# A change to a kernel

A Trainium2 kernel in raw Bass. Each change is traced through the code before it is run; then its result is given, and at the end why.

## The inputs

From the reference program:

~~~python
D_MODEL = 1024
BATCH = 1
SEQ = 256
DEPTH = 1
N_META = 16
LEAD = 128
N_PAD = LEAD - N_META
M_HEADS = 4
M_HEAD_DIM = D_MODEL // M_HEADS
M_INNER = M_HEADS * M_HEAD_DIM
CONV_W = 4
CHUNK = 64
F_BIAS_LO = 3.0
F_BIAS_HI = 6.0
A_HEADS = 8
A_HEAD_DIM = D_MODEL // (2 * A_HEADS)
A_VDIM = 2 * A_HEAD_DIM
A_INNER = A_HEADS * A_VDIM
Q_BLOCK = 128
N_EXPERTS = 16
N_GROUPS = 4
EXPERTS_PER_GROUP = N_EXPERTS // N_GROUPS
TOP_K = 2
D_EXPERT = D_MODEL
DN_ALPHA = (2 * DEPTH) ** 0.25
DN_BETA = (8 * DEPTH) ** -0.25
LN_EPS = 1e-5
NEG = -1e30
SPLITS = (M_INNER, M_INNER, M_HEADS, M_HEADS, A_INNER, A_INNER, A_INNER, D_MODEL, D_MODEL)
D_IN = 7176
kernel_name = 'hybrid_mlstm_diffattn_groupmoe_block'
~~~

The reference program's inputs, by name, type and shape:

~~~text
x: float32 [1, 256, 1024]
meta_tokens: float32 [16, 1024]
ln_in_g: float32 [1024]
ln_in_b: float32 [1024]
w_in: float32 [1, 1024, 7176]
conv_w: float32 [1, 4, 1024]
conv_b: float32 [1, 1024]
wq_m: float32 [1, 4, 256, 256]
wk_m: float32 [1, 4, 256, 256]
wv_m: float32 [1, 4, 256, 256]
b_i: float32 [1, 4]
b_f: float32 [1, 4]
m_norm_g: float32 [1, 1024]
lam_q1: float32 [1, 64]
lam_k1: float32 [1, 64]
lam_q2: float32 [1, 64]
lam_k2: float32 [1, 64]
a_norm_g: float32 [1, 128]
w_branch_m: float32 [1, 1024, 1024]
w_branch_a: float32 [1, 1024, 1024]
w_out: float32 [1, 1024, 1024]
ln1_g: float32 [1, 1024]
ln1_b: float32 [1, 1024]
ln2_g: float32 [1, 1024]
ln2_b: float32 [1, 1024]
w_router: float32 [1024, 16]
router_bias: float32 [16]
w_gate_e: float32 [1, 16, 1024, 1024]
w_up_e: float32 [1, 16, 1024, 1024]
w_down_e: float32 [1, 16, 1024, 1024]
~~~

## The kernel

This version passes the check below. Parts that the changes do not touch are left out, as marked.

~~~python
import math
from contextlib import ExitStack
import concourse.bass as bass
from concourse import mybir
F32 = mybir.dt.float32
F32R = mybir.dt.float32r
I32 = mybir.dt.int32
BF16 = mybir.dt.bfloat16
ALU = mybir.AluOpType
ACT = mybir.ActivationFunctionType
AX = mybir.AxisListType
P = 128
D = 1024
KB = D // P
META = 16
T = 256
S = META + T
TT = T // P
# ... lines 19 to 22 left out
NE, NG, EPG = 16, 4, 4
# ... lines 24 to 31 left out
XM, OG, KA, QA, VA, GA, WM, GB, WA = range(9)
COLUMN = {XM: 0, OG: 1024, QA: 2056, KA: 3080, VA: 4104, GA: 5128, GB: 6152}
MATRICES = [XM, OG, "heads", KA, QA, VA, GA, WM, GB, WA, "out"]
PIECES = 2 * KB
NBUF = 4
OUT_BASE = PIECES * 9
# ... lines 38 to 53 left out
    def settle(self):
        self.eng.wait_ge(self.sem, self.base + self.n)
def build(ctx, nc, x, meta, ln_in_g, ln_in_b, w_in, conv_w, conv_b, wq, wk, wv, b_i, b_f, m_norm_g,
          lam_q1, lam_k1, lam_q2, lam_k2, a_norm_g, w_bm, w_ba, w_out, ln1_g, ln1_b, ln2_g, ln2_b,
# ... lines 58 to 68 left out
    raw = perm("raw", [P, 3, KB, D])
    split_area = top[0]
    whi = perm("whi", [P, NBUF, 4 * P], F32R)
    wlo = perm("wlo", [P, NBUF, 4 * P], F32R)
    ident = perm("ident", [P, P])
# ... lines 74 to 76 left out
    before = perm("before", [P, P])
# ... lines 78 to 113 left out
    hres = at("hres", [P, TT, D], 17408)
    F = 25600
    xt = at("xt", [P, 3, D], F)
    rows_in = at("rows_in", [P, 2, D], F + 12288)
# ... lines 118 to 139 left out
    hh = at("hh", [P, TT, D], F + 55616)
    va = at("va", [P, 3, D], F)
    qa = at("qa", [P, 2, KB, T], F + 12288)
    vat = at("vat", [P, KB, S], F + 28672)
    oall = at("oall", [P, TT, D], F + 28672)
# ... lines 145 to 158 left out
    h1 = at("h1", [P, TT, D], F)
    acc = at("acc", [P, TT, D], F + 8192)
    h1t = at("h1t", [P, KB, T], 0)
    lgt = at("lgt", [NE, T], F + 16384)
    rt = at("rt", [P, 16, TT * NE], F + 17408)
    gsb = at("gsb", [P, D], 9216)
    usb = at("usb", [P, D], 13312)
# ... lines 166 to 181 left out
    gate_x = at("gate_x", [P, KB, D], F + 31264)
    up_x = (at("up_x0", [P, 2, D], split_area + 8192 - work),
            at("up_x1", [P, 2, D], 0))
    zsb = at("zsb", [P, D], 17408)
# ... lines 186 to 189 left out
    rows1 = at("rows1", [P, 2, D], F + 23072)
    ps = nc.alloc_psum_tensor("ps", [P, 8, 512], F32)
# ... lines 192 to 195 left out
    s.x_in2 = nc.alloc_semaphore("x_in2")
    s.crow_in = nc.alloc_semaphore("crow_in")
    s.rows_in_in = nc.alloc_semaphore("rows_in_in")
    s.gb_in = nc.alloc_semaphore("gb_in")
    s.lam_in = nc.alloc_semaphore("lam_in")
    s.wif_in = nc.alloc_semaphore("wif_in")
# ... lines 202 to 208 stand in the diff
    s.consts = nc.alloc_semaphore("consts")
    s.dve = nc.alloc_semaphore("dve")
    s.act = nc.alloc_semaphore("act")
    s.pool = nc.alloc_semaphore("pool")
# ... lines 213 to 218 stand in the diff
    s.ht_t = nc.alloc_semaphore("ht_t")
    s.h_full = nc.alloc_semaphore("h_full")
    s.h_hi = nc.alloc_semaphore("h_hi")
    s.h_lo = nc.alloc_semaphore("h_lo")
    s.wif_split = nc.alloc_semaphore("wif_split")
    s.if_done = nc.alloc_semaphore("if_done")
    s.hi_ready = nc.alloc_semaphore("hi_ready")
    s.lo_ready = nc.alloc_semaphore("lo_ready")
    s.pieces_used = nc.alloc_semaphore("pieces_used")
# ... lines 228 to 274 left out
    s.ym_full = nc.alloc_semaphore("ym_full")
    s.ya_full = nc.alloc_semaphore("ya_full")
    s.merged_s = nc.alloc_semaphore("merged_s")
    s.mg_hi_s = nc.alloc_semaphore("mg_hi_s")
    s.mg_lo_s = nc.alloc_semaphore("mg_lo_s")
    s.resid_done = nc.alloc_semaphore("resid_done")
    s.var1 = nc.alloc_semaphore("var1")
# ... lines 282 to 287 stand in the diff
    s.h1t_dve = nc.alloc_semaphore("h1t_dve")
    s.logit_done = nc.alloc_semaphore("logit_done")
    s.logit_sb = nc.alloc_semaphore("logit_sb")
    s.logit_t = nc.alloc_semaphore("logit_t")
    s.router_exp = nc.alloc_semaphore("router_exp")
    s.exp_r = nc.alloc_semaphore("exp_r")
# ... lines 294 to 339 left out
    def _(sp):
        dram = {WM: w_bm[0], WA: w_ba[0], "out": w_out[0]}
        free = {KA: ("lo", 1), QA: ("lo", 2), VA: ("heads", 0), GA: ("lo", 3), WM: ("lo", 4),
                GB: ("lo", 5), WA: ("lo", 6), "out": ("lo", 7)}
        for j in range(3):
            src = meta if j == 0 else x[0, P * (j - 1):P * j, :]
            sp.dma_start(xt[0:src.shape[0], j, :], src).then_inc((s.x_in0, s.x_in1, s.x_in2)[j], 16)
        sp.wait_ge(s.x_in1, 16)
        for m, what in enumerate(MATRICES):
            if what == OG:
                sp.wait_ge(raw_in[0][0], 16)
                for j, v in enumerate((ln_in_g, ln_in_b)):
                    sp.dma_start(rows_in[:, j, :], v.partition_broadcast(P)).then_inc(s.rows_in_in, 16)
            if what == KA:
                sp.dma_start(wr[:], w_router.rearrange("(k p) e -> p k e", p=P)).then_inc(s.wr_in, 16)
                sp.dma_start(rbias[:], router_bias.partition_broadcast(P)).then_inc(s.rb_in, 16)
            if what == "heads":
                for j, w in enumerate((wq, wk, wv)):
# ... lines 358 to 360 left out
            if what in free:
                kind, done = free[what]
                if kind == "lo":
                    sp.wait_ge(s.lo_ready, PIECES * done)
                else:
                    sp.wait_ge(s.hp_done, 28)
            for q in range(4):
                if what == XM:
# ... lines 369 to 374 left out
                else:
                    src = rows_of(w_in[0, :, COLUMN[what]:COLUMN[what] + D], q)
                sp.dma_start(raw_quarter(m % 3, q), src).then_inc(raw_in[m % 3][q], 16)
        for j, (w, done) in enumerate(((w_gate, 8), (w_up, 9), (w_down, 10))):
            if j == 2:
                sp.wait_ge(s.mg_lo_s, KB)
                for q in range(4):
                    sp.dma_start(gate_x[:, 2 * q:2 * q + 2, :], rows_of(w_gate[0, 1], q)).then_inc(gate_x_in[q], 16)
# ... lines 383 to 389 stand in the diff
        def expert_rows(w, e, q):
            return w[0, bass.ds(e, 1), 256 * q:256 * q + 256, :].rearrange("e (j p) c -> p (e j) c", p=P)
        def last_block(e):
            return sp.value_load(blocks[0:1, 2, bass.ds(e, 1)], min_val=0, max_val=UNITS)
        def fetch_gate(e, odd):
            last = last_block(e - 2)
            for q in range(4):
                sp.wait_ge(s.gate_used, last * 4 + (q + 1))
                if odd:
# ... lines 399 to 401 left out
        def fetch_rest(e, odd):
            first = isinstance(e, int) and e == 1
            if not first:
                last = last_block(e - 2)
                for q in range(2):
                    sp.wait_ge(s.up_used, last * 4 + (q + 1))
                    if odd:
# ... lines 409 to 420 left out
        half = NE // 4 - 1
        with sp.Fori(0, half) as i:
# ... lines 423 to 426 left out
        with sp.Fori(half, NE // 2 - 2) as i:
# ... lines 428 to 439 left out
    def _(pool):
        own = Steps(pool, s.pool)
        for t, v in ((ident, 0.0), (late, 0.0), (ahead, 0.0), (before, 1.0), (sel, 0.0), (ones, 1.0),
# ... lines 443 to 456 left out
        own(pool.affine_select(out=ident[:], in_=ident[:], compare_op=ALU.not_equal, fill=1.0, base=0,
                               pattern=[[-1, P]], channel_multiplier=1))
        own(pool.affine_select(out=late[:], in_=late[:], compare_op=ALU.is_gt, fill=BIG, base=1,
                               pattern=[[1, P]], channel_multiplier=-1))
        own(pool.affine_select(out=ahead[:], in_=ahead[:], compare_op=ALU.is_gt, fill=-BIG, base=1,
                               pattern=[[-1, P]], channel_multiplier=1))
        own(pool.affine_select(out=before[:], in_=before[:], compare_op=ALU.is_gt, fill=0.0, base=0,
                               pattern=[[1, P]], channel_multiplier=-1))
        own(pool.affine_select(out=sel[:], in_=sel[:], compare_op=ALU.not_equal, fill=1.0, base=0,
                               pattern=[[-1, MH], [0, P]], channel_multiplier=1))
        own.settle()
        pool.drain().then_inc(s.consts, 1)
        pool.wait_ge(s.var_ready, 3)
# ... lines 470 to 482 stand in the diff
                pool.wait_ge(s.conv_sig, i * 2 + (j + 1))
                pool.tensor_tensor(xc[:, bass.ds(i * 2 + j, 1), :], xc[:, bass.ds(i * 2 + j, 1), :],
                                   csig[:, j:j + 1, :], ALU.mult).then_inc(s.xc_ready, 1)
        pool.wait_ge(s.if_done, 1)
        pool.wait_ge(s.xc_ready, KB + 2)
        pool.memset(vm[:, :, :, MD:MD + 1], 1.0).then_inc(s.vm_ones, 1)
# ... lines 489 to 497 left out
        pool.memset(qa[0:AD, 1, :, :], 0.0).then_inc(s.qa_zero, 1)
        pool.wait_ge(s.qa_zero, 2)
        pool.wait_ge(s.var8, 1)
        pool.tensor_tensor(rstd8[:], ve8[:], minus_half[:, 0:TT * MH], ALU.pow).then_inc(s.rstd8_ready, 1)
        pool.wait_ge(s.vara, 1)
        pool.tensor_tensor(rstda[:], vea[:], minus_half[:], ALU.pow).then_inc(s.rstda_ready, 1)
# ... lines 504 to 516 stand in the diff
        for t in range(TT):
            pool.wait_ge(s.fin_var, t + 1)
            pool.tensor_tensor(rstd[:, t:t + 1], ve[:, t:t + 1], minus_half[:, t:t + 1], ALU.pow).then_inc(s.fin_rstd, 1)
    @block.scalar
    def _(act):
        for r0, v in ((0, conv_w[0].rearrange("w (b c) -> (w b) c", c=P)), (32, conv_b[0].rearrange("(b c) -> b c", c=P)),
                      (40, ln_in_g.rearrange("(b c) -> b c", c=P)), (48, ln_in_b.rearrange("(b c) -> b c", c=P)),
                      (56, m_norm_g[0].rearrange("(b c) -> b c", c=P)), (64, a_norm_g),
                      (65, ln1_g[0].rearrange("(b c) -> b c", c=P)), (73, ln1_b[0].rearrange("(b c) -> b c", c=P))):
# ... lines 526 to 530 left out
        for j, v in enumerate((lam_q1, lam_q2, lam_k1, lam_k2)):
            act.dma_start(lamv[:, j, :], v[0].partition_broadcast(P)).then_inc(s.lam_in, 16)
        for k in range(KB):
            act.wait_ge(s.h_full, k + 1)
            act.copy(hi_h[:, k, :], hfull[:, k % 2, :]).then_inc(s.h_hi, 1)
        def split(section, blk, odd):
            for kh in range(2):
                if section == XM:
# ... lines 539 to 542 left out
                act.wait_ge(s.pieces_used, blk * 2 + (PIECES * section + kh + 1))
                b = 2 * odd + kh
                act.copy(whi[:, b, :].rearrange("p (k c) -> p k c", c=P), piece(section, blk, kh)).then_inc(s.hi_ready, 1)
        def evacuate(section, blk, odd):
            if section in (WM, WA):
                return
            act.wait_ge(s.pieces_used, blk * 2 + (PIECES * section + 2 + NBUF))
            src = ps[:, bank(section, odd), :]
            b1 = bass.ds(blk, 1)
            if section == XM:
                act.copy(xm[:, b1, CONV - 1:], src[:, 0:S].unsqueeze(1)).then_inc(evac[XM], 1)
            elif section == OG:
                act.activation(ot[:, b1, :], src[:, 0:T].unsqueeze(1), ACT.Sigmoid).then_inc(evac[OG], 1)
            elif section == KA:
                act.copy(ka[:, b1, :], src[:, 0:S].unsqueeze(1)).then_inc(evac[KA], 1)
            elif section == QA:
                act.mul(qa[0:AD, 0, b1, :], src[0:AD, 0:T].unsqueeze(1), AD ** -0.5)
                act.mul(qa[AD:P, 1, b1, :], src[AD:P, 0:T].unsqueeze(1), AD ** -0.5).then_inc(evac[QA], 1)
            elif section == VA:
                act.copy(vat[:, b1, :], src[:, 0:S].unsqueeze(1)).then_inc(evac[VA], 1)
            else:
                act.activation(sg[:, b1, :], src[:, 0:T].unsqueeze(1), ACT.Sigmoid).then_inc(evac[section], 1)
        def stream(section, following, extra=None):
            if section in (XM, OG, GA, GB, WA):
                for blk in range(KB - 2):
                    split(section, blk + 1, (blk + 1) % 2)
                    evacuate(section, blk, blk % 2)
                    if extra:
                        extra(blk, blk % 2)
            else:
                with act.Fori(0, KB // 2 - 1) as i:
                    for j in range(2):
                        split(section, i * 2 + (j + 1), (j + 1) % 2)
                        evacuate(section, i * 2 + j, j)
                        if extra:
                            extra(i * 2 + j, j)
            split(section, KB - 1, 1)
            evacuate(section, KB - 2, 0)
            if extra:
                extra(KB - 2, 0)
            if following == "out":
                split_out(0)
                split_out(1)
            elif following is not None:
                split(following, 0, 0)
            evacuate(section, KB - 1, 1)
            if extra:
                extra(KB - 1, 1)
        def split_out(n):
            if n % 4 == 0:
                act.wait_ge(raw_in[slot_of("out")][n // 4], 16 * lap_of("out"))
            act.wait_ge(s.pieces_used, OUT_BASE + n + 1)
            act.copy(whi[:, n % NBUF, :], out_piece(n)).then_inc(s.hi_ready, 1)
        def conv_sigmoid(behind, odd):
# ... lines 597 to 601 left out
            act.activation(csig[:, odd, :], xc[:, bass.ds(blk, 1), :], ACT.Sigmoid).then_inc(s.conv_sig, 1)
        split(XM, 0, 0)
        act.wait_ge(s.wif_in, 16)
        act.wait_ge(s.consts, 1)
        for narrow, wide in ((ident_b, ident), (late_b, late), (ahead_b, ahead)):
            act.copy(narrow[:], wide[:]).then_inc(s.masks_ready, 1)
        act.copy(wif_hi[:, :, 0:MH], wif[:, :, MH:2 * MH]).then_inc(s.wif_split, 1)
        act.copy(wif_hi[:, :, 32:32 + MH], wif[:, :, 0:MH]).then_inc(s.wif_split, 1)
# ... lines 610 to 616 stand in the diff
        for g in range(16):
            act.wait_ge(s.hp_done, g + 1)
            if g % 2 == 0:
                act.copy(qm[:, g // 2, :], ps[:, 4 + g % 4, 0:T]).then_inc(s.hp_act, 1)
            else:
                act.mul(km[:, g // 2, :], ps[:, 4 + g % 4, 0:S], MD ** -0.5).then_inc(s.hp_act, 1)
# ... lines 623 to 628 left out
        for g in range(16, 28):
# ... lines 630 to 632 left out
            act.copy(vm[0:n, st, h, 0:MD], ps[0:n, 4 + g % 4, 0:MD]).then_inc(s.hp_act, 1)
# ... lines 634 to 645 left out
        stream(KA, QA)
        act.wait_ge(s.qa_zero, 2)
        stream(QA, VA)
        stream(VA, None)
        for g in range(6):
            st, half = divmod(g, 2)
            n = STILES[st][1]
            act.wait_ge(s.va_t, g + 1)
            act.copy(va[0:n, st, 512 * half:512 * half + 512], ps[0:n, 4 + g % 4, :]).then_inc(s.va_ready, 1)
        def softmax_exp(h):
# ... lines 656 to 659 left out
            for t, (c0, n) in ((1, (144, S)), (0, (0, 144))):
                for half in range(2):
                    last = act.activation(ea[:, h % 2, half, c0:c0 + n], ps[:, 4 + 2 * (h % 2) + half, c0:c0 + n],
                                          ACT.Exp, bias=nmax[:, h % 2, t, half:half + 1],
                                          accum_out=rsum[:, h % 2, t, half:half + 1])
# ... lines 665 to 673 left out
        for h in range(AH):
# ... lines 675 to 681 left out
            act.copy(att[:], ps[:, 0, 0:3 * P]).then_inc(s.at_act, 1)
        split(GA, 0, 0)
        squares(AH - 1)
        def branch_hi(full, hi_sem, hi):
            def step(blk, odd):
                act.wait_ge(full, blk + 1)
                act.copy(hi[:, bass.ds(blk, 1), :], mtmp[:, odd:odd + 1, :]).then_inc(hi_sem, 1)
            return step
        stream(GA, WM, branch_hi(s.ym_full, s.ym_hi_s, ym_hi))
        stream(WM, GB)
        act.wait_ge(evac[WM], KB + 2)
        stream(GB, WA, branch_hi(s.ya_full, s.ya_hi_s, ya_hi))
        def merged_hi(ahead, odd):
            blk = ahead - 1
            if blk >= 0:
                act.wait_ge(s.merged_s, blk + 3)
                act.copy(mg_hi[:, blk, :], merged[:, blk, :]).then_inc(s.mg_hi_s, 1)
# ... lines 699 to 708 stand in the diff
            act.activation(h1t[:, k, :], turned1[:, k, :], ACT.Identity, bias=chan[:, C_L1B + k:C_L1B + k + 1],
                           scale=chan[:, C_L1G + k:C_L1G + k + 1]).then_inc(s.h1t_act, 1)
        act.activation(table_load[:], neglam[0:1, :], ACT.Exp)
        act.wait_ge(s.logit_done, 1)
        act.copy(lgt[:], ps[0:NE, 4, 0:T]).then_inc(s.logit_sb, 1)
        act.wait_ge(s.router_exp, 1)
# ... lines 715 to 722 stand in the diff
        act.wait_ge(s.units_ready, 1)
        count = act.value_load(total[:], min_val=NE, max_val=UNITS - 2)
        with act.Fori(0, count) as u:
            for half in range(2):
                act.wait_ge(s.gate_used, u * 4 + 4)
                act.copy(gsb[:, 512 * half:512 * half + 512], ps[:, half, :]).then_inc(s.gsb_ready, 1)
            for half in range(2):
                act.wait_ge(s.up_used, u * 4 + 4)
                act.copy(usb[:, 512 * half:512 * half + 512], ps[:, 2 + half, :]).then_inc(s.usb_ready, 1)
            act.wait_ge(s.gate_ready, u + 1)
            act.activation(gsig[:], gate[:], ACT.Sigmoid).then_inc(s.gsig_ready, 1)
            for half in range(2):
                act.wait_ge(s.down_used, u * 4 + 4)
                act.copy(zsb[:, 512 * half:512 * half + 512], ps[:, 6 + half, :]).then_inc(s.z_ready, 1)
    @block.vector
    def _(dve):
        own = Steps(dve, s.dve)
        for j, n in enumerate((META, P, P)):
            dve.wait_ge((s.x_in0, s.x_in1, s.x_in2)[j], 16)
            for c in range(2):
                own(dve.bn_stats(stats[0:n, j, c, :], xt[0:n, j, 512 * c:512 * c + 512]))
        own.settle()
        for j, n in enumerate((META, P, P)):
            own(dve.bn_aggr(mv[0:n, j, :], stats[0:n, j, :, :]))
        own.settle()
        for j, n in enumerate((META, P, P)):
            dve.tensor_scalar(ve[0:n, j:j + 1], mv[0:n, j, 1:2], EPS, None, ALU.add).then_inc(s.var_ready, 1)
        dve.wait_ge(s.rstd_ready, 2)
        for j, n in enumerate((META, P, P)):
            dve.tensor_scalar(xt[0:n, j, :], xt[0:n, j, :], mv[0:n, j, 0:1], rstd[0:n, j:j + 1],
                              ALU.subtract, ALU.mult).then_inc(s.xn_ready, 1)
# ... lines 754 to 761 left out
        for k in range(KB):
# ... lines 763 to 765 left out
            dve.tensor_scalar(hfull[:, k % 2, :], ps[:, k % 4, 0:S], chan[:, C_LNG + k:C_LNG + k + 1],
                              chan[:, C_LNB + k:C_LNB + k + 1], ALU.mult, ALU.add).then_inc(s.h_full, 1)
# ... lines 768 to 770 left out
        def split(section, blk, odd):
            for kh in range(2):
                b = 2 * odd + kh
                dve.wait_ge(s.hi_ready, blk * 2 + (PIECES * section + kh + 1))
# ... lines 775 to 777 left out
        def evacuate(section, blk, odd):
            if section not in (WM, WA):
                return
            dve.wait_ge(s.pieces_used, blk * 2 + (PIECES * section + 2 + NBUF))
            src = ps[:, bank(section, odd), 0:T].unsqueeze(1)
            b1 = bass.ds(blk, 1)
            if section == WM:
                dve.tensor_tensor(merged[:, b1, :], src, sg[:, b1, :], ALU.mult).then_inc(evac[WM], 1)
            else:
                dve.wait_ge(s.merged_s, blk + 1)
                dve.tensor_tensor(mtmp[:, odd:odd + 1, :], src, sg[:, b1, :], ALU.mult).then_inc(evac[WA], 1)
                dve.wait_ge(evac[WA], blk + 3)
                dve.tensor_tensor(merged[:, b1, :], mtmp[:, odd:odd + 1, :], merged[:, b1, :],
# ... lines 791 to 797 stand in the diff
                    extra(blk, blk % 2)
            else:
                with dve.Fori(0, KB // 2 - 1) as i:
                    own.base = i * (2 * per)
                    for j in range(2):
                        if ahead_of:
                            ahead_of(i * 2 + j, j)
                        split(section, i * 2 + (j + 1), (j + 1) % 2)
                        evacuate(section, i * 2 + j, j)
                        if extra:
                            extra(i * 2 + j, j)
                assert own.n == n0 + 2 * per
                own.base = 0
                own.n = n0 + (KB - 2) * per
            if ahead_of:
                ahead_of(KB - 2, 0)
            split(section, KB - 1, 1)
            evacuate(section, KB - 2, 0)
            if extra:
                extra(KB - 2, 0)
            if ahead_of:
                ahead_of(KB - 1, 1)
            if following == "out":
                split_out(0)
                split_out(1)
            elif following is not None:
                split(following, 0, 0)
            evacuate(section, KB - 1, 1)
            if extra:
                extra(KB - 1, 1)
        def split_out(n):
            dve.wait_ge(s.hi_ready, OUT_BASE + n + 1)
            dve.tensor_tensor(wlo[:, n % NBUF, :], out_piece(n), whi[:, n % NBUF, :].bitcast(F32),
                              ALU.subtract).then_inc(s.lo_ready, 1)
        def conv(last_blk, odd):
            if not odd:
                return
            pair = [last_blk - 1 if isinstance(last_blk, int) else dve.snap(last_blk - 1), last_blk]
            for blk in pair:
                own(dve.tensor_scalar(xc[:, bass.ds(blk, 1), :], xm[:, bass.ds(blk, 1), 0:S], c_conv(0, blk),
                                      chan[:, bass.ds(blk + C_CONVB, 1)], ALU.mult, ALU.add))
            for w in range(1, CONV):
                for b, blk in enumerate(pair):
                    dve.wait_ge(s.dve, own.base + own.n - 1 + (w == CONV - 1 and b == 1))
                    ins = dve.scalar_tensor_tensor(out=xc[:, bass.ds(blk, 1), :], in0=xm[:, bass.ds(blk, 1), w:w + S],
                                                   scalar=c_conv(w, blk), in1=xc[:, bass.ds(blk, 1), :],
                                                   op0=ALU.mult, op1=ALU.add)
# ... lines 845 to 848 left out
        split(XM, 0, 0)
        dve.wait_ge(s.wif_split, 2)
        for a, b in ((0, MH), (32, 0)):
            own(dve.tensor_tensor(wif_lo[:, :, a:a + MH], wif[:, :, b:b + MH],
                                  wif_hi[:, :, a:a + MH].bitcast(F32), ALU.subtract))
        own.settle()
        dve.sem_inc(s.wif_split, 1)
        dve.wait_ge(s.lam_in, 64)
# ... lines 857 to 863 stand in the diff
        own(dve.tensor_tensor(neglam[:], lams[:, 3:4], lams[:, 2:3], ALU.subtract))
        own.settle()
        own(dve.tensor_scalar(neglam[:], neglam[:], -LAM_INIT, None, ALU.add))
        dve.wait_ge(s.gb_in, 32)
        dve.wait_ge(s.if_done, 1)
        own(dve.memset(scan[:, :, 0:SCAN], 0.0))
        own(dve.tensor_scalar(gtmp[:, 0, :], ps[0:MH, 0, 0:S], gate_bias[:, 1:2], None, ALU.add))
# ... lines 871 to 887 left out
        b_at = prefix(0, 1, ALU.add)
        own(dve.scalar_tensor_tensor(out=gtmp[:, 0, :], in0=scan[:, 2, SCAN:], scalar=gate_bias[:, 0:1],
                                     in1=scan[:, b_at, SCAN:], op0=ALU.add, op1=ALU.subtract))
# ... lines 891 to 901 left out
        for g in range(4):
            t, half = divmod(g, 2)
            dve.wait_ge(s.ot_t, g + 1)
            dve.tensor_copy(hh[:, t, 512 * half:512 * half + 512], ps[:, g, :]).then_inc(s.ot_ready, 1)
# ... lines 906 to 945 left out
        def head_stats(blk, odd):
            own(dve.bn_stats(stats8[:, bass.ds(blk, 1), :].rearrange("p a b -> p (a b)"),
                             hh8[:, bass.ds(blk, 1), :].rearrange("p a b -> p (a b)")))
        def head_norm(blk, odd):
# ... lines 950 to 952 left out
        stream(KA, QA, head_stats, per=1)
# ... lines 954 to 957 left out
        dve.tensor_scalar(ve8[:], mv8[:, :, 1], EPS, None, ALU.add).then_inc(s.var8, 1)
        dve.wait_ge(s.rstd8_ready, 1)
        stream(QA, VA, head_norm)
        stream(VA, None)
        def row_max(h):
            dve.wait_ge(s.s_done, h + 1)
            b = 4 + 2 * (h % 2)
            for t, (c0, n) in enumerate(((0, 144), (144, S))):
                last = dve.tensor_reduce(nmax[:, h % 2, t, :], ps[:, b:b + 2, c0:c0 + n], AX.X, ALU.max, negate=True)
            last.then_inc(s.nmax_done, 1)
        def combine(h):
            e = h % 2
            for t, (c0, n) in ((1, (144, S)), (0, (0, 144))):
# ... lines 971 to 976 left out
                ins = dve.scalar_tensor_tensor(out=ea[:, e, 0, c0:c0 + n], in0=ea[:, e, 1, c0:c0 + n],
                                               scalar=rinv[:, e, t, 1:2], in1=ea[:, e, 0, c0:c0 + n],
                                               op0=ALU.mult, op1=ALU.add)
# ... lines 980 to 999 left out
        def output_norm(blk, odd):
            two = bass.ds(blk * 2, 2)
            dve.wait_ge(s.rstda_ready, 1)
            dve.tensor_tensor(o4[:, two, :], o4[:, two, :], rstda[:, two].unsqueeze(2).to_broadcast([P, 2, AV]),
                              ALU.mult).then_inc(s.ya_ready, 1)
        def branch(full, hi_sem, lo_sem, hi, lo, gain):
            def scale(blk, odd):
                dve.wait_ge(lo_sem, blk + 1)
                dve.tensor_scalar(mtmp[:, odd:odd + 1, :], turned[:, bass.ds(blk, 1), :], gain(blk), None,
                                  ALU.mult).then_inc(full, 1)
            def low(blk, odd):
                dve.wait_ge(hi_sem, blk + 1)
                b1 = bass.ds(blk, 1)
                dve.tensor_tensor(lo[:, b1, :], mtmp[:, odd:odd + 1, :], hi[:, b1, :].bitcast(F32),
# ... lines 1014 to 1021 left out
        dve.tensor_scalar(vea[:], ssq[:], 1.0 / AV, EPS, ALU.mult, ALU.add).then_inc(s.vara, 1)
        dve.wait_ge(s.o_copied, AH)
        def norm_and_low(blk, odd):
            output_norm(blk, odd)
            low(blk, odd)
        stream(GA, WM, norm_and_low, ahead_of=scale)
        stream(WM, GB)
        dve.wait_ge(s.ya_t, 1)
        scale, low = branch(s.ya_full, s.ya_hi_s, s.ya_lo_s, ya_hi, ya_lo, lambda blk: chan[:, C_AG:C_AG + 1])
        stream(GB, WA, low, ahead_of=scale)
        def merged_lo(ahead, odd):
            blk = ahead - 1
            if blk >= 0:
                dve.wait_ge(s.mg_hi_s, blk + 1)
                dve.tensor_tensor(mg_lo[:, blk, :], merged[:, blk, :], mg_hi[:, blk, :].bitcast(F32),
                                  ALU.subtract).then_inc(s.mg_lo_s, 1)
        dve.wait_ge(s.ya_lo_s, KB + 2)
        dve.sem_inc(s.merged_s, 2)
        stream(WA, "out", merged_lo)
        merged_lo(KB, 0)
        for n in range(2, PIECES):
            split_out(n)
        def variance(t, buf, summed, ready):
            for c in range(2):
                dve.wait_ge(*summed(c))
                own(dve.bn_stats(stats[:, t, c, :], buf[:, t, 512 * c:512 * c + 512]))
            own.settle()
            own(dve.bn_aggr(mv[:, t, :], stats[:, t, :, :]))
# ... lines 1050 to 1056 stand in the diff
                                         in0=hres[:, t, 512 * c:512 * c + 512], scalar=ALPHA,
                                         in1=ps[:, 4 + 2 * t + c, :], op0=ALU.mult,
                                         op1=ALU.add).then_inc(s.resid_done, 1)
            variance(t, h1, lambda c: (s.resid_done, 2 * t + c + 1), s.var1)
        for t in range(TT):
            dve.wait_ge(s.rstd1, t + 1)
            dve.tensor_scalar(h1[:, t, :], h1[:, t, :], mv[:, t, 0:1], rstd[:, t:t + 1],
                              ALU.subtract, ALU.mult).then_inc(s.xn1_ready, 1)
        for k in range(4):
            dve.wait_ge(s.h1_t, 1 if k < 2 else 3)
            dve.tensor_scalar(h1t[:, k, :], turned1[:, k, :], chan[:, C_L1G + k:C_L1G + k + 1],
                              chan[:, C_L1B + k:C_L1B + k + 1], ALU.mult, ALU.add).then_inc(s.h1t_dve, 1)
# ... lines 1069 to 1072 left out
        def first_max(src, r_eq, r_key, r_one, out_row, groups):
            n = NG if groups else NE
            rank = rank16[:, NE - n:NE].unsqueeze(1).to_broadcast([P, TT, n])
            own(dve.tensor_reduce(r_one, src, AX.X, ALU.max))
            own.settle()
            own(dve.tensor_tensor(r_eq, src, r_one.unsqueeze(2).to_broadcast([P, TT, n]), ALU.is_equal))
# ... lines 1079 to 1083 left out
            own(dve.tensor_tensor(out_row, r_key, r_one.unsqueeze(2).to_broadcast([P, TT, n]), ALU.is_equal))
# ... lines 1085 to 1088 left out
        def pick_tokens(e, b):
            for t in range(TT):
                dve.tensor_scalar(pick[:, t, :], slotno[:].rearrange("p a b -> p (a b)"), boff[:, bass.ds(b, 1)],
                                  slot[:, t, bass.ds(e, 1)], ALU.add, ALU.is_equal).then_inc(s.pick_ready, 1)
# ... lines 1093 to 1106 left out
        own(dve.tensor_tensor(val(2), val(1), rt[:, 15, 8:8 + TT].unsqueeze(2).to_broadcast([P, TT, NE]), ALU.mult))
        own.settle()
        dve.wait_ge(s.rb_in, 16)
        own(dve.tensor_tensor(val(3), val(2), rbias[:].unsqueeze(1).to_broadcast([P, TT, NE]), ALU.add))
# ... lines 1111 to 1117 left out
        own(dve.tensor_scalar(g8, g8, BIG, -BIG, ALU.mult, ALU.add))
        own.settle()
        own(dve.tensor_tensor(grp(3), grp(3), rt[:, 4, 0:TT * NG].rearrange("p (t g) -> p t g", g=NG).unsqueeze(3)
                              .to_broadcast([P, TT, NG, EPG]), ALU.add))
        own.settle()
        first_max(val(3), val(5), val(6), rt[:, 15, 16:16 + TT], val(7), False)
        own(dve.scalar_tensor_tensor(out=val(3), in0=val(7), scalar=-3.0 * BIG, in1=val(3), op0=ALU.mult, op1=ALU.add))
        own.settle()
        first_max(val(3), val(5), val(6), rt[:, 15, 20:20 + TT], val(8), False)
        dve.tensor_tensor(mask[:], val(7), val(8), ALU.add).then_inc(s.mask_ready, 1)
# ... lines 1128 to 1130 left out
        own(dve.tensor_reduce(rt[:, 15, 24:24 + TT], val(9), AX.X, ALU.add))
# ... lines 1132 to 1135 left out
        own(dve.scalar_tensor_tensor(out=slot[:], in0=ps[:, 6, 0:TT * NE].rearrange("p (t e) -> p t e", e=NE),
                                     scalar=1.0, in1=mask[:], op0=ALU.add, op1=ALU.mult))
        own(dve.tensor_copy(counts[:], ps[0:1, 6, 2 * NE:3 * NE]))
        own.settle()
        own(dve.tensor_scalar(slot[:], slot[:], -1.0, None, ALU.add))
        own.settle()
        pick_tokens(0, 0)
        own(dve.tensor_tensor(comb[:], val(9), rt[:, 15, 28:28 + TT].unsqueeze(2).to_broadcast([P, TT, NE]), ALU.mult))
        own(dve.tensor_scalar(nblk_f[:], counts[:], float(SLOTS), 1.0, ALU.is_gt, ALU.add))
        own.settle()
        for c in (2, 3):
            own(dve.scalar_tensor_tensor(out=nblk_f[:], in0=counts[:], scalar=float(c * SLOTS), in1=nblk_f[:],
                                         op0=ALU.is_gt, op1=ALU.add))
# ... lines 1149 to 1152 left out
        for step in (1, 2, 4, 8):
            own(dve.tensor_tensor(ends_f[:, 1 - src, 32:], ends_f[:, src, 32:], ends_f[:, src, 32 - step:32 - step + NE],
                                  ALU.add))
# ... lines 1156 to 1159 left out
        own(dve.tensor_scalar(blocks[:, 2, :], ends_f[:, src, 32:], -1.0, None, ALU.add))
# ... lines 1161 to 1167 left out
        every = unitno[:].unsqueeze(2).to_broadcast([1, UNITS, NE])
        own(dve.tensor_tensor(passed[:], every, ends_f[:, src, 32:].unsqueeze(1).to_broadcast([1, UNITS, NE]), ALU.is_ge))
        own.settle()
        own(dve.tensor_reduce(unit_f[:, 0, :], passed[:], AX.X, ALU.add))
        own.settle()
        own(dve.tensor_tensor(passed[:], passed[:], nblk_f[:].unsqueeze(1).to_broadcast([1, UNITS, NE]), ALU.mult))
        own.settle()
        own(dve.tensor_reduce(unit_f[:, 1, :], passed[:], AX.X, ALU.add))
# ... lines 1176 to 1186 left out
        with dve.Fori(0, count) as u:
            dve.wait_ge(s.tg_done, u + 1)
            dve.tensor_reduce(gate[:], ps[:, 4:6, :].rearrange("p a (k h s) -> p (a k) s h", h=2, s=SLOTS), AX.X,
                              ALU.add).then_inc(s.gate_ready, 1)
# ... lines 1191 to 1194 left out
            dve.tensor_reduce(upv[:], ps[:, 6:8, :].rearrange("p a (k h s) -> p (a k) s h", h=2, s=SLOTS), AX.X,
                              ALU.add).then_inc(s.moe_dve, 1)
            dve.wait_ge(s.moe_dve, u * 2 + 2)
            dve.tensor_tensor(hid[:], gate[:], upv[:], ALU.mult).then_inc(s.hid_ready, 1)
            for j in range(4):
# ... lines 1200 to 1202 left out
                dve.tensor_tensor(acc[:, t, cols], ps[:, 2 + j, :], acc[:, t, cols], ALU.add).then_inc(s.acc_added, 1)
# ... lines 1204 to 1213 left out
        for t in range(TT):
            for c in range(2):
                cols = slice(512 * c, 512 * c + 512)
                dve.wait_ge(s.scat_done, count * 4 + (2 * t + c + 1))
                dve.tensor_tensor(acc[:, t, cols], ps[:, 2 + 2 * t + c, :], acc[:, t, cols],
                                  ALU.add).then_inc(s.acc_added, 1)
            variance(t, acc, lambda c: (s.acc_added, count * 4 + (2 * t + c + 5)), s.fin_var)
        dve.wait_ge(s.rows2_in, 32)
        for t in range(TT):
            own(dve.scalar_tensor_tensor(out=acc[:, t, :], in0=acc[:, t, :], scalar=mv[:, t, 0:1],
                                         in1=rows1[:, 0, :], op0=ALU.subtract, op1=ALU.mult))
            dve.wait_ge(s.fin_rstd, t + 1)
            own.settle()
            dve.scalar_tensor_tensor(out=acc[:, t, :], in0=acc[:, t, :], scalar=rstd[:, t:t + 1],
                                     in1=rows1[:, 1, :], op0=ALU.mult, op1=ALU.add).then_inc(s.fin_ready, 1)
    @block.tensor
    def _(pe):
        mm = pe.matmul
        pe.sem_inc(s.pieces_used, NBUF)
        def keep_warm(bank_no, n):
            for _ in range(n):
                mm(ps[:, bank_no, 0:P], ident[:], ident[:], start=True, stop=True)
        pe.wait_ge(s.consts, 1)
        pe.wait_ge(s.crow_in, 128)
        pe.transpose(ps[:, 7, 0:81], crow[:], ident[0:81, 0:81]).then_inc(s.rows_t, 1)
        pe.wait_ge(s.xn_ready, 3)
        for k in range(KB):
# ... lines 1241 to 1243 left out
            pe.transpose(ps[:, k % 4, 0:META], xt[0:META, 0, c], ident[0:META, 0:META])
            pe.transpose(ps[:, k % 4, META:META + P], xt[:, 1, c], ident[:])
            pe.transpose(ps[:, k % 4, META + P:S], xt[:, 2, c], ident[:]).then_inc(s.ht_t, 1)
        keep_warm(7, 16)
        pe.wait_ge(s.h_lo, KB)
        def stream(section, hi, lo, c0, before_sem):
            n = S - c0 if section in (XM, OG, KA, QA, VA, GA, GB) else T
            if before_sem is not None:
                pe.wait_ge(*before_sem)
            pe.sem_inc(evac[section], 2)
            with pe.Fori(0, KB // 2) as i:
                for j in range(2):
                    o = ps[:, bank(section, j), 0:n]
                    pe.wait_ge(evac[section], i * 2 + (j + 1))
                    for kh in range(2):
                        b = 2 * j + kh
                        pe.wait_ge(s.lo_ready, i * 4 + (PIECES * section + 2 * j + kh + 1))
                        for kk in range(4):
                            k = 4 * kh + kk
                            w1, w2 = whi[:, b, P * kk:P * kk + P], wlo[:, b, P * kk:P * kk + P]
                            mm(o, w1, hi[:, k, c0:c0 + n], start=(k == 0), stop=False)
                            mm(o, w1, lo[:, k, c0:c0 + n], start=False, stop=False)
                            last = mm(o, w2, hi[:, k, c0:c0 + n], start=False, stop=(k == KB - 1))
                        last.then_inc(s.pieces_used, 1)
        stream(XM, hi_h, lo_h, 0, None)
        stream(OG, hi_h, lo_h, META, None)
        pe.wait_ge(s.wif_split, 3)
        pe.wait_ge(evac[XM], KB + 2)
        o = ps[0:64, 0, 0:S]
        for k in range(KB):
            for n, (w, m) in enumerate(((wif_hi, hi_h), (wif_hi, lo_h), (wif_lo, hi_h))):
# ... lines 1275 to 1296 left out
        for st, (s0, n) in enumerate(STILES):
            pe.transpose(ps[0:n, 7, MH * st:MH * st + MH], gtmp[:, 0, s0:s0 + n], ident[0:MH, 0:MH])
        for t in range(TT):
            last = pe.transpose(ps[:, 7, 12 + MH * t:12 + MH * t + MH], gtmp[:, 1, META + P * t:META + P * t + P],
                                ident[0:MH, 0:MH])
        last.then_inc(s.gates_t, 1)
        pe.wait_ge(evac[OG], KB + 2)
        for g in range(4):
            t, half = divmod(g, 2)
            for k in range(4):
                last = pe.transpose(ps[:, g, P * k:P * k + P], ot[:, 4 * half + k, P * t:P * t + P], ident[:])
            last.then_inc(s.ot_t, 1)
        def scores(h):
# ... lines 1310 to 1316 left out
            for st, (c0, t0, rows, m0, mn) in enumerate(((0, 0, P, META, 112), (256, 112, P, 0, P),
# ... lines 1318 to 1326 left out
            for st, (c0, t0, rows) in enumerate(((0, 0, P), (256, 112, P), (400, 240, META))):
# ... lines 1328 to 1349 left out
        stream(KA, hi_h, lo_h, 0, (s.hh_done, TT * (MH - 1)))
        pe.wait_ge(s.hh_done, TT * MH)
        stream(QA, hi_h, lo_h, META, None)
        stream(VA, hi_h, lo_h, 0, (evac[KA], KB + 2))
        pe.wait_ge(evac[QA], KB + 2)
        pe.wait_ge(evac[VA], KB + 2)
        for g in range(6):
            st, half = divmod(g, 2)
# ... lines 1358 to 1360 left out
            for k in range(4):
                last = pe.transpose(ps[0:n, 4 + g % 4, P * k:P * k + P], vat[:, 4 * half + k, s0:s0 + n], ident[:])
            last.then_inc(s.va_t, 1)
        def attend(h):
# ... lines 1365 to 1368 left out
            for half in range(2):
                b = 4 + 2 * (h % 2) + half
                for t, (c0, n) in enumerate(((0, 144), (144, S))):
                    mm(ps[:, b, c0:c0 + n], qa[:, half, h, P * t:P * t + P], ka[:, h, 0:n], start=True, stop=False,
# ... lines 1373 to 1376 left out
        def turn(src, turned):
            for k in range(KB):
                for t in range(TT):
                    c = T * (k % 2) + P * t
                    last = pe.transpose(ps[:, 4 + k // 2, c:c + P], src[:, t, P * k:P * k + P], ident[:])
# ... lines 1382 to 1384 left out
        for h in range(AH):
# ... lines 1386 to 1390 left out
            pe.transpose(ps[:, 0, 0:P], ea[:, e, 0, 0:P], ident[:])
            pe.transpose(ps[:, 0, P:2 * P], ea[:, e, 0, 144:144 + P], ident[:])
            pe.transpose(ps[:, 0, 2 * P:3 * P], ea[:, e, 0, 144 + P:144 + 2 * P], ident[:])
            pe.transpose(ps[0:META, 1, 0:P], ea[:, e, 0, P:P + META], ident[:])
            pe.transpose(ps[0:META, 1, P:2 * P], ea[:, e, 0, 144 + 2 * P:144 + S], ident[:]).then_inc(s.tr_done, 1)
# ... lines 1396 to 1413 left out
        stream(GA, hi_h, lo_h, META, (s.o_copied, AH))
# ... lines 1415 to 1418 left out
        stream(WM, ym_hi, ym_lo, 0, (evac[GA], KB + 2))
        stream(GB, hi_h, lo_h, META, None)
        pe.wait_ge(s.ya_lo_s, KB + 2)
        stream(WA, ya_hi, ya_lo, 0, (evac[WM], KB + 2))
        for n in range(PIECES):
            k, half = divmod(n, 2)
            pe.wait_ge(s.mg_lo_s, k + 1)
            pe.wait_ge(s.lo_ready, OUT_BASE + n + 1)
            for t in range(TT):
                o = ps[:, 4 + 2 * t + half, :]
                c = slice(P * t, P * t + P)
                mm(o, mg_hi[:, k, c], whi[:, n % NBUF, :], start=(k == 0), stop=False)
                mm(o, mg_lo[:, k, c], whi[:, n % NBUF, :], start=False, stop=False)
                last = mm(o, mg_hi[:, k, c], wlo[:, n % NBUF, :], start=False, stop=(k == KB - 1))
            last.then_inc(s.pieces_used, 1)
        pe.wait_ge(evac[GB], KB + 2)
        pe.wait_ge(evac[WA], KB + 2)
        keep_warm(0, 26)
        for t in range(TT):
            pe.wait_ge(s.xn1_ready, t + 1)
            for k in (0, 1, 4, 5, 2, 3, 6, 7):
                last = pe.transpose(turned1[:, k, P * t:P * t + P], h1[:, t, P * k:P * k + P], ident[:])
                if t == TT - 1 and k % 2:
                    last.then_inc(s.h1_t, 1)
        pe.wait_ge(s.wr_in, 16)
        pe.wait_ge(s.resid_done, 2 * TT)
        for n, k in enumerate((0, 4, 1, 5, 2, 6, 3, 7)):
# ... lines 1446 to 1455 stand in the diff
        mm(ps[:, 6, 0:NE], before[:], mask[:, 0, :], start=True, stop=True, **g)
        mm(ps[:, 6, NE:2 * NE], ones[:], mask[:, 0, :], start=True, stop=False, **g)
        mm(ps[:, 6, NE:2 * NE], before[:], mask[:, 1, :], start=False, stop=True, **g)
        mm(ps[:, 6, 2 * NE:3 * NE], ones[:], mask[:, 0, :], start=True, stop=False, **g)
        mm(ps[:, 6, 2 * NE:3 * NE], ones[:], mask[:, 1, :], start=False, stop=True, **g).then_inc(s.rank_done, 1)
        pe.sem_inc(s.acc_added, 4)
# ... lines 1462 to 1465 left out
                   stop=True).then_inc(s.scat_done, 1)
        def gather():
            for k in range(KB):
                for t in range(TT):
                    last = mm(ps[:, k // 4, P * (k % 4):P * (k % 4) + P], h1[:, t, P * k:P * k + P],
                              pick[:, t, :], start=(t == 0), stop=(t == 1))
# ... lines 1472 to 1478 stand in the diff
            def product(j, lhs, bank0, used):
                for q in range(4):
                    w = raw[:, ESLOT[j], 2 * q:2 * q + 2, :]
                    if j == 0 and odd:
                        w = gate_x[:, 2 * q:2 * q + 2, :]
                        pe.wait_ge(gate_x_in[q], e * 8 + 8)
                    elif j == 1 and q < 2 and odd:
# ... lines 1486 to 1504 left out
            for k in range(KB):
                last = pe.transpose(ps[:, 4 + k // 4, P * (k % 4):P * (k % 4) + P], gsb[:, P * k:P * k + P], ident[:])
# ... lines 1507 to 1509 left out
            for k in range(KB):
                last = pe.transpose(ps[:, 6 + k // 4, P * (k % 4):P * (k % 4) + P], usb[:, P * k:P * k + P], ident[:])
# ... lines 1512 to 1515 left out
            for t in range(TT):
                last = pe.transpose(ps[:, 0, P * t:P * t + P], wpick[:, t, :], ident[:])
# ... lines 1518 to 1523 left out
        with pe.Fori(0, NE // 2) as i:
            for odd in range(2):
                e = pe.snap(i * 2 + odd)
                blocks_of_e = pe.value_load(blocks[0:1, 0, bass.ds(e, 1)], min_val=1, max_val=MAXBLK)
                first = pe.value_load(blocks[0:1, 1, bass.ds(e, 1)], min_val=0, max_val=UNITS)
                with pe.Fori(0, blocks_of_e) as b:
                    unit(pe.snap(first + b), e, odd)
# ... lines 1531 to 1535 left out
_INS = ['x', 'meta_tokens', 'ln_in_g', 'ln_in_b', 'w_in', 'conv_w', 'conv_b', 'wq_m', 'wk_m', 'wv_m', 'b_i', 'b_f',
        'm_norm_g', 'lam_q1', 'lam_k1', 'lam_q2', 'lam_k2', 'a_norm_g', 'w_branch_m', 'w_branch_a', 'w_out',
        'ln1_g', 'ln1_b', 'ln2_g', 'ln2_b', 'w_router', 'router_bias', 'w_gate_e', 'w_up_e', 'w_down_e']
_OUTS = [((1, T, D), 'float32')]
def kernel(**inputs):
# ... lines 1541 to 1549 left out
    for i, (shape, dtype) in enumerate(_OUTS):
# ... lines 1551 to 1556 left out
~~~

## The check

Each version is built for the chip and then run in the instruction-level simulator with its race detector on. The run must end, and the outputs must be finite and agree with the reference within bounds. A version can fail by a data race, a semaphore race, a deadlock, NaN or inf, wrong values, a read of memory that it has not written, or a refusal by the build. The simulator fills memory that was never written with NaN and refuses most reads of bytes that still belong to an earlier tile.

## Change 1, to the kernel above

~~~diff
--- before.py
+++ after.py
@@ -202,7 +202,6 @@
     s.wr_in = nc.alloc_semaphore("wr_in")
     s.rb_in = nc.alloc_semaphore("rb_in")
     s.heads_in = nc.alloc_semaphore("heads_in")
-    s.rows1_in = nc.alloc_semaphore("rows1_in")
     s.rows2_in = nc.alloc_semaphore("rows2_in")
     s.stored = nc.alloc_semaphore("stored")
     s.masks_ready = nc.alloc_semaphore("masks_ready")
@@ -213,6 +212,7 @@
     s.xn_ready = nc.alloc_semaphore("xn_ready")
     s.var_ready = nc.alloc_semaphore("var_ready")
     s.rstd_ready = nc.alloc_semaphore("rstd_ready")
+    s.hres_scaled = nc.alloc_semaphore("hres_scaled")
     s.hres_ready = nc.alloc_semaphore("hres_ready")
     s.rows_t = nc.alloc_semaphore("rows_t")
     s.chan_ready = nc.alloc_semaphore("chan_ready")
@@ -282,6 +282,7 @@
     s.rstd1 = nc.alloc_semaphore("rstd1")
     s.xn1_ready = nc.alloc_semaphore("xn1_ready")
     s.h1_ready = nc.alloc_semaphore("h1_ready")
+    s.h1_back = nc.alloc_semaphore("h1_back")
     s.acc_ready = nc.alloc_semaphore("acc_ready")
     s.h1_t = nc.alloc_semaphore("h1_t")
     s.h1t_act = nc.alloc_semaphore("h1t_act")
@@ -383,7 +384,7 @@
             sp.wait_ge(s.lo_ready, PIECES * done)
             for q in range(4):
                 sp.dma_start(raw_quarter(ESLOT[j], q), rows_of(w[0, 0], q)).then_inc(raw_in[ESLOT[j]][q], 16)
-        for q, (read, n) in enumerate(((s.pieces_used, OUT_BASE + PIECES + NBUF), (s.logit_done, 1))):
+        for q, (read, n) in enumerate(((s.pieces_used, OUT_BASE + PIECES + NBUF), (s.h1_back, 2 * TT))):
             sp.wait_ge(read, n)
             sp.dma_start(up_x[q][:], rows_of(w_up[0, 1], q)).then_inc(up_x_in[q], 16)
         sp.wait_ge(s.units_ready, 1)
@@ -470,13 +471,6 @@
         pool.tensor_tensor(rstd[0:META, 0:1], ve[0:META, 0:1], minus_half[0:META, 0:1],
                            ALU.pow).then_inc(s.rstd_ready, 1)
         pool.tensor_tensor(rstd[:, 1:3], ve[:, 1:3], minus_half[:, 1:3], ALU.pow).then_inc(s.rstd_ready, 1)
-        pool.wait_ge(s.xn_ready, 3)
-        pool.wait_ge(s.rows_in_in, 32)
-        own(pool.tensor_tensor(hres[:], xt[:, 1:3, :], rows_in[:, 0, :].unsqueeze(1).to_broadcast([P, TT, D]),
-                               ALU.mult))
-        own.settle()
-        pool.tensor_tensor(hres[:], hres[:], rows_in[:, 1, :].unsqueeze(1).to_broadcast([P, TT, D]),
-                           ALU.add).then_inc(s.hres_ready, 1)
         pool.sem_inc(s.xc_ready, 2)
         with pool.Fori(0, KB // 2) as i:
             for j in range(2):
@@ -504,13 +498,6 @@
         for t in range(TT):
             pool.wait_ge(s.var1, t + 1)
             pool.tensor_tensor(rstd[:, t:t + 1], ve[:, t:t + 1], minus_half[:, t:t + 1], ALU.pow).then_inc(s.rstd1, 1)
-        pool.wait_ge(s.h1_t, 4)
-        pool.wait_ge(s.xn1_ready, TT)
-        pool.wait_ge(s.rows1_in, 32)
-        own(pool.tensor_tensor(h1[:], h1[:], rows1[:, 0, :].unsqueeze(1).to_broadcast([P, TT, D]), ALU.mult))
-        own.settle()
-        pool.tensor_tensor(h1[:], h1[:], rows1[:, 1, :].unsqueeze(1).to_broadcast([P, TT, D]),
-                           ALU.add).then_inc(s.h1_ready, 1)
         pool.wait_ge(s.resid_done, 2 * TT)
         pool.memset(zsb[:], 0.0).then_inc(s.z_ready, 2)
         pool.memset(wpt[:], 0.0).then_inc(s.wpt_ready, 1)
@@ -610,7 +597,7 @@
         stream(XM, OG)
         act.wait_ge(s.lam_sum, 1)
         act.activation(lams[:, 2:4], lams[:, 0:2], ACT.Exp).then_inc(s.lam_exp, 1)
-        act.wait_ge(s.hres_ready, 1)
+        act.wait_ge(s.hres_ready, TT)
         stream(OG, None, conv_sigmoid)
         for odd in range(2):
             conv_sigmoid(KB + odd, odd)
@@ -699,10 +686,6 @@
         stream(WA, "out", merged_hi)
         merged_hi(KB, 0)
         for n in range(2, PIECES):
-            if n == NBUF:
-                act.wait_ge(s.mg_lo_s, KB)
-                for j, v in enumerate((ln1_g, ln1_b)):
-                    act.dma_start(rows1[:, j, :], v[0].partition_broadcast(P)).then_inc(s.rows1_in, 16)
             split_out(n)
         for k in range(4, KB):
             act.wait_ge(s.h1_t, 2 if k < 6 else 4)
@@ -715,8 +698,12 @@
         for t in range(TT):
             act.activation(rt[:, 1, NE * t:NE * t + NE], rt[:, 0, NE * t:NE * t + NE], ACT.Exp,
                            bias=rt[:, 15, t:t + 1], accum_out=rt[:, 15, 4 + t:5 + t]).then_inc(s.exp_r, 1)
-        act.wait_ge(s.h1_ready, 1)
         for t in range(TT):
+            for half in range(2):
+                act.wait_ge(s.h1_back, 2 * t + half + 1)
+                act.copy(h1[:, t, 512 * half:512 * half + 512], ps[:, 2 * t + half, :]).then_inc(s.h1_ready, 1)
+        for t in range(TT):
+            act.wait_ge(s.h1_ready, 2 * t + 2)
             act.mul(acc[:, t, :], h1[:, t, :], ALPHA).then_inc(s.acc_ready, 1)
         for j, v in enumerate((ln2_g, ln2_b)):
             act.dma_start(rows1[:, j, :], v[0].partition_broadcast(P)).then_inc(s.rows2_in, 16)
@@ -791,7 +778,7 @@
                                   ALU.add).then_inc(s.merged_s, 1)
         def stream(section, following, extra=None, per=0, ahead_of=None):
             n0 = own.n
-            if section == WA:
+            if section in (XM, WA):
                 for blk in range(KB - 2):
                     split(section, blk + 1, (blk + 1) % 2)
                     evacuate(section, blk, blk % 2)
@@ -857,7 +844,19 @@
         own(dve.tensor_tensor(lamp[:], lamv[:, 0:2, :], lamv[:, 2:4, :], ALU.mult))
         own.settle()
         dve.tensor_reduce(lams[:, 0:2], lamp[:], AX.X, ALU.add).then_inc(s.lam_sum, 1)
-        stream(XM, OG)
+        def residual(blk, odd):
+            n = blk - 2
+            if n not in range(2 * TT):
+                return
+            t, add = n % TT, n // TT
+            dve.wait_ge(s.rows_in_in, 32)
+            if add:
+                dve.wait_ge(s.hres_scaled, t + 1)
+                dve.tensor_tensor(hres[:, t, :], hres[:, t, :], rows_in[:, 1, :], ALU.add).then_inc(s.hres_ready, 1)
+            else:
+                dve.wait_ge(s.xn_ready, t + 2)
+                dve.tensor_tensor(hres[:, t, :], xt[:, t + 1, :], rows_in[:, 0, :], ALU.mult).then_inc(s.hres_scaled, 1)
+        stream(XM, OG, residual)
         dve.wait_ge(evac[XM], KB + 2)
         stream(OG, None, conv, per=CONV - 1)
         dve.wait_ge(s.lam_exp, 1)
@@ -1050,7 +1049,7 @@
             own.settle()
             dve.tensor_scalar(ve[:, t:t + 1], mv[:, t, 1:2], EPS, None, ALU.add).then_inc(ready, 1)
         dve.wait_ge(s.pieces_used, OUT_BASE + PIECES + NBUF)
-        dve.wait_ge(s.hres_ready, 1)
+        dve.wait_ge(s.hres_ready, TT)
         for t in range(TT):
             for c in range(2):
                 dve.scalar_tensor_tensor(out=h1[:, t, 512 * c:512 * c + 512],
@@ -1446,10 +1445,18 @@
             pe.wait_ge(s.h1t_dve if k < 4 else s.h1t_act, k % 4 + 1)
             last = mm(ps[0:NE, 4, 0:T], wr[:, k, :], h1t[:, k, :], start=(n == 0), stop=(n == KB - 1))
         last.then_inc(s.logit_done, 1)
+        def turn_back(t):
+            for half in range(2):
+                for k in range(4):
+                    last = pe.transpose(ps[:, 2 * t + half, P * k:P * k + P], h1t[:, 4 * half + k, P * t:P * t + P],
+                                        ident[:])
+                last.then_inc(s.h1_back, 1)
+        turn_back(0)
         pe.wait_ge(s.logit_sb, 1)
         for t in range(TT):
             last = pe.transpose(ps[:, 5, NE * t:NE * t + NE], lgt[:, P * t:P * t + P], ident[0:NE, 0:NE])
         last.then_inc(s.logit_t, 1)
+        turn_back(1)
         keep_warm(7, 26)
         pe.wait_ge(s.mask_ready, 1)
         g = dict(skip_group_check=True)
@@ -1472,7 +1479,7 @@
             last.then_inc(s.gath_done, 1)
         keep_warm(7, 6)
         pe.wait_ge(s.pick_ready, TT)
-        pe.wait_ge(s.h1_ready, 1)
+        pe.wait_ge(s.h1_ready, 2 * TT)
         gather()
         pe.wait_ge(s.units_ready, 1)
         def unit(u, e, odd):
~~~

### Trace

1. The hunks, in diff order.
   - Semaphores: `rows1_in` goes. `hres_scaled` and `h1_back` come.
   - SP: the `up_x[1]` fetch waits for `h1_back` ≥ 2*TT = 4 instead of `logit_done` ≥ 1.
   - Pool, head: the two `hres` operations go, with the waits on `xn_ready` 3 and `rows_in_in` 32.
   - Pool, tail: the two `h1` operations go, with the waits on `h1_t` 4, `xn1_ready` and `rows1_in`.
   - ACT: `hres_ready` is awaited at TT. The ln1 DMAs into `rows1` and their `mg_lo_s` wait go. Four copies from PSUM banks 0-3 into `h1` are added, and `acc` waits on them.
   - DVE: `stream` unrolls XM. `residual` writes `hres`. The later `hres_ready` wait is TT.
   - PE: `turn_back` transposes `h1t` into banks 0-3. The gather waits for `h1_ready` 4.

2. `residual` by hand, with TT = 2 and `n = blk - 2`.
   - blk 0 and 1 give n = -2 and -1, so it returns.
   - blk 2: t=0, multiply, waits `xn_ready` ≥ 2.
   - blk 3: t=1, multiply, waits `xn_ready` ≥ 3.
   - blk 4: t=0, add, waits `hres_scaled` ≥ 1.
   - blk 5: t=1, add, waits `hres_scaled` ≥ 2.
   - blk 6 and 7 give n = 4 and 5, so it returns.
   
   `xn_ready` counts j=0,1,2 in order, so 2 covers `xt[:, 1]` and 3 covers `xt[:, 2]`. `hres_ready` reaches exactly 2.

3. `n not in range(...)` needs a Python integer. Does XM deliver one? `if section in (XM, WA):` takes `for blk in range(KB - 2)`, and the tail passes KB-2 and KB-1. All are integers. The skipped branch's `own.base` bookkeeping had per=0, and `residual` never calls `own`, so the step count stays at n0.

4. Can the multiply-then-add on one engine read stale bytes? The Trainium skill's VectorE page says its drain does not make a same-engine read-after-write safe. The add waits on `hres_scaled`, which the multiply itself increments. The multiply waits on `xn_ready`, which the writers of `xt` increment. Both reads of `rows_in` sit behind `rows_in_in` ≥ 32, the sum of its two DMAs.

5. Could DVE wait for ever at blk 2? SP issues `rows_in` under `what == OG`, after `raw_in[0][0]` ≥ 16, the first XM quarter. Nothing there depends on DVE. ACT's wait for `hres_ready` stands after its XM stream, so the pieces that DVE needs to reach blk 5 have been split by then.

6. Do `xt` and `rows_in` live too long? `xt` is now read up to blk 3 of XM and `rows_in` up to blk 5. ACT writes `xm` during XM, and in the old code nothing ordered that against Pool's reads, since ACT waited for `hres_ready` only after the stream. So `xm` cannot have relied on those reads being over. OG evacuation follows the TT wait, which covers both adds. DVE's own conv comes later, behind its wait for `evac[XM]` ≥ KB + 2.

7. Pool lost its early waits. Its next work is `xc`, after `conv_sig`. ACT raises that in `conv_sigmoid`, behind `hres_ready` TT, so Pool's writes are still ordered after DVE's reads of `xt` and `rows_in`. `vm` follows `if_done` and `xc_ready`, later still.

8. Pool's tail: `zsb` at 17408 occupies 4096 bytes of `hres` (17408 to 25600). `pool.wait_ge(s.resid_done, 2 * TT)` stays, and the resid operations are the last printed readers of `hres`. `wpt` is now cleared earlier, possibly before `xn1_ready` and `h1_t`. Its address is in a left-out line, so overlap cannot be settled there; no printed line shows one.

9. `turn_back` writes banks 0-3. Is `turned1` there, still being read? Its definition is left out; suppose it is. DVE reads k = 0..3 and ACT k = 4..7, and each read increments `h1t_dve` or `h1t_act`. The logit loop walks k = 0,4,1,5,2,6,3,7 with waits of `k % 4 + 1`, ending at 4 on both. So every read is complete before `turn_back(0)`, and every `h1t` byte is written.

10. Values: for t=1, half=1, k=2, the input is `h1t[:, 6, 128:256]`, channels 768-895 by tokens 128-255. It lands in bank 3, columns 256-383, and ACT copies it to `h1[:, 1, 768:896]`. That is the right place. `h1t` holds the normalised value times gain plus bias, by `C_L1G` and `C_L1B`, which is what Pool computed from the ln1 rows.

11. Bank conflicts: during `turn_back(0)` (banks 0, 1) ACT copies logits from bank 4. During `turn_back(1)` (banks 2, 3) DVE can read bank 5, and ACT can read banks 0 and 1 after `h1_back` 1 and 2. The copy of bank 2 waits for 3, that of bank 3 for 4. `keep_warm(7, …)` and the rank matmuls use 7 and 6. The gather writes banks 0 and 1 after `h1_ready` 4, and the printed unit work follows it.

12. ACT overwrites `h1`, which PE read for `turned1`. PE issued those transposes before the ones that raise `h1_back`; the skill's TensorE page says matmuls complete in program order, and a transpose is a matmul there. So `h1_back` covers the old reads, and through `xn1_ready` DVE's writes. `acc[:, t, :]` waits for `h1_ready` 2t+2: 2, then 4, both halves of each row.

13. A cycle? PE: logits, `turn_back(0)`, `logit_sb`, `logit_t`, `turn_back(1)`, `mask_ready`. ACT: `logit_sb`, `router_exp`, exps, then the copies. DVE's routing needs `logit_t` and `exp_r`, both raised before any ACT wait for `h1_back`. `turn_back` itself has no wait. SP's wait for 4 needs no later fetch of its own. No circle closes.

14. `up_x[1]` covers bytes 0 to 8192, exactly `h1t`. Its last readers are now `turn_back(1)`; the fourth `h1_back` increment is on the last of them. The old code let this DMA start at `logit_done`, so no other routing tile can be living there.

15. `rows1` lost its ln1 load and the `mg_lo_s` wait. The remaining ln2 DMA is issued after ACT passed `h1_back` 4, by which time PE had waited for `mg_lo_s` 8 and finished its out matmuls. No printed consumer of `rows1_in` remains, and the old `rows1` reader on Pool is gone. DVE reads it behind `rows2_in` 32.

16. Weighing: no printed line shows a fault. The riskiest new access is the write of banks 0-3 and `h1` over older contents; the logit loop's waits to 4 on `h1t_dve` and `h1t_act`, `act.wait_ge(s.h1_back, 2 * t + half + 1)` and `pe.wait_ge(s.h1_ready, 2 * TT)` close it. What remains is `wpt`'s unprinted address. The version is expected to pass.

Verdict before the run: it passes the check (chance of passing: 88 in 100).

### Result

The version passed the check. It also gave the right result on a Trainium2 chip.

## Why change 1 passed

A near version failed with a data race:

~~~text
RaceCondition: Single-core race (core 0)
WRITE(up_x1_158) without proper synchronization with prior op READ(h1t_135) which is PE instruction #2285, but this WRITE is only synchronized with PE instructions through #2284. The current op is SDMA packets on HWDGE queue of SP (qSPDynamicHW) engines 0,1,2,3,4,5,6,7,8,9,10,11,12,13,14,15 (#67 on engine 0).
Prior Instruction I-5283 :  PE Matmult out=[dt.float32@ps_set:[[4096, 128], [1, 128]]] in=[dt.float32@ident_52_set:[[128, 128], [1, 128]], dt.float32@h1t_135_set:[[2048, 128], [1, 128]]] start_tensor_calc=True stop_tensor_calc=True is_transpose=True tile_size=(128, 128) tile_position=(0, 0) 
[cut]
~~~

From that version to this one:

~~~diff
--- before.py
+++ after.py
@@ -385,5 +385,5 @@
             for q in range(4):
                 sp.dma_start(raw_quarter(ESLOT[j], q), rows_of(w[0, 0], q)).then_inc(raw_in[ESLOT[j]][q], 16)
-        for q, (read, n) in enumerate(((s.pieces_used, OUT_BASE + PIECES + NBUF), (s.logit_done, 1))):
+        for q, (read, n) in enumerate(((s.pieces_used, OUT_BASE + PIECES + NBUF), (s.h1_back, 2 * TT))):
             sp.wait_ge(read, n)
             sp.dma_start(up_x[q][:], rows_of(w_up[0, 1], q)).then_inc(up_x_in[q], 16)
~~~

One place where the change can break is the reuse of `h1t`. `h1t` and `up_x[1]` both start at 0, and each takes 8192 bytes per partition (8 x 256 and 2 x 1024 fp32 values). The change adds late readers of `h1t`: `turn_back` runs 8 transposes per call, 16 in all, after the logit matmuls that used to be its last readers. The SP fetch into `up_x[1]` must therefore wait for them.

It does, through `(s.h1_back, 2 * TT)`. `last.then_inc(s.h1_back, 1)` sits on the last transpose of each half, so the value 4 means all four halves are done. The Trainium skill's TensorE page says matmuls complete in program order, so that last increment covers the earlier transposes too.

The near version differs only in that pair, `(s.logit_done, 1)`. Its message names a write of `up_x1_158` against a read of `h1t_135` by PE #2285, an `is_transpose=True` matmul with `ident`, ordered only after #2284. Likely #2284 is the logit matmul that raises `logit_done` and #2285 the first transpose of `turn_back(0)`; the message does not name them so. The deciding rule comes from the message: a DMA's write must be synchronized with every earlier read of those bytes by another engine.

The trace in hindsight. Step 14 decided it: `up_x[1]` "covers bytes 0 to 8192, exactly `h1t`", and "the fourth `h1_back` increment is on the last of them". The near run bears this out, although step 16 names the bank 0-3 and `h1` writes as riskiest instead. Step 9 supposed where `turned1` lies, and step 8 left `wpt`'s address open because both lines are left out. Step 13 took DVE's waits on `logit_t` and `exp_r` from left-out lines, and step 14 inferred the absence of other routing tiles from the old code. The simulator pass shows no race from these there, and the right chip result is consistent with that, but neither reveals the unprinted addresses.

To carry over. When a change adds later reads of a tile whose bytes a DMA then reuses, check that the DMA's wait moves to a semaphore raised by the last new reader, with the count that covers every group.
